# A change to a kernel

A Trainium2 kernel in Tile. Each change is traced through the code before it is run; then its result is given, and at the end why.

## The inputs

From the reference program:

~~~python
D_MODEL = 1024
BATCH = 1
SEQ = 512
DEPTH = 2
DEC_BATCH = 8
DEC_SEQ = 8
PAST_LEN = 4096
PAGE_SIZE = 128
D_MIX = D_MODEL
DN_HEAD_DIM = 128
DN_WIDTH = D_MIX // 2
DN_HEADS = DN_WIDTH // DN_HEAD_DIM
DN_CONV = 4
DN_CHUNK = 64
POOL_WINDOWS = (2, 4, 8, 16)
POOL_GROUPS = len(POOL_WINDOWS)
POOL_WIDTH = D_MIX // 4
POOL_GROUP_DIM = POOL_WIDTH // POOL_GROUPS
POOL_BUF = max(POOL_WINDOWS) - 1
SC_WIDTH = D_MIX - DN_WIDTH - POOL_WIDTH
SC_CONV = 3
D_FF = 2816
FFN_CONV = 3
EPS = 1e-6
SPLITS = (3 * DN_WIDTH, DN_WIDTH, DN_HEADS, DN_HEADS, POOL_WIDTH, SC_WIDTH, SC_WIDTH, SC_WIDTH)
D_IN = sum(SPLITS)
kernel_name = "hybrid_delta_pool_shortconv_decoder_step"
_drawn_inputs = setup_inputs
def setup_inputs(seed: int = 0) -> dict:
    key = jax.random.key(seed)
    ks = iter(jax.random.split(key, 32))
    def nrm(shape, scale=1.0):
        return jax.random.normal(next(ks), shape, jnp.float32) * scale
    dt = jnp.exp(jax.random.uniform(next(ks), (DEPTH, DN_HEADS), jnp.float32,
                                    minval=math.log(1e-3), maxval=math.log(1e-1)))
    return {
        "x_prompt": nrm((BATCH, SEQ, D_MODEL)),
        "x_sample": nrm((DEC_BATCH, DEC_SEQ, D_MODEL)),
        "state_delta": nrm((DEPTH, DEC_BATCH, DN_HEADS, DN_HEAD_DIM, DN_HEAD_DIM), 0.1),
        "state_delta_conv": nrm((DEPTH, DEC_BATCH, DN_CONV - 1, 3 * DN_WIDTH)),
        "state_pool": nrm((DEPTH, DEC_BATCH, POOL_BUF, POOL_WIDTH)),
        "state_sconv": nrm((DEPTH, DEC_BATCH, SC_CONV - 1, SC_WIDTH)),
        "state_ffn_conv": nrm((DEPTH, DEC_BATCH, FFN_CONV - 1, D_FF)),
        "norm_mix": 1.0 + nrm((DEPTH, D_MODEL), 0.05),
        "w_in": nrm((DEPTH, D_MODEL, D_IN), D_MODEL ** -0.5),
        "dn_conv_w": nrm((DEPTH, DN_CONV, 3 * DN_WIDTH), 0.5),
        "dn_a_log": jnp.log(jax.random.uniform(next(ks), (DEPTH, DN_HEADS), jnp.float32, minval=1.0, maxval=16.0)),
        "dn_dt_bias": dt + jnp.log(-jnp.expm1(-dt)),
        "dn_out_norm": 1.0 + nrm((DEPTH, DN_HEAD_DIM), 0.05),
        "pool_w": nrm((DEPTH, POOL_GROUPS, POOL_GROUP_DIM, POOL_GROUP_DIM), POOL_GROUP_DIM ** -0.5),
        "pool_scale": 0.5 + nrm((DEPTH, POOL_WIDTH), 0.1),
        "sconv_w": nrm((DEPTH, SC_CONV, SC_WIDTH), 0.5),
        "w_out": nrm((DEPTH, D_MIX, D_MODEL), D_MIX ** -0.5),
        "norm_ffn": 1.0 + nrm((DEPTH, D_MODEL), 0.05),
        "w_ffn_gate": nrm((DEPTH, D_MODEL, D_FF), D_MODEL ** -0.5),
        "ffn_conv_w": nrm((DEPTH, FFN_CONV, D_FF), 0.5),
        "w_ffn_up": nrm((DEPTH, D_MODEL, D_FF), D_MODEL ** -0.5),
        "w_ffn_down": nrm((DEPTH, D_FF, D_MODEL), D_FF ** -0.5),
        "final_norm": 1.0 + nrm((D_MODEL,), 0.05),
    }
def setup_inputs(seed=0):
    import zlib
    import numpy as np
    out = dict(_drawn_inputs(seed))
    spreads = {}
    factors = {}
    for name, (base, spread) in spreads.items():
        noise = np.random.default_rng([zlib.crc32(name.encode()), seed]).standard_normal(out[name].shape)
        drawn = base * np.exp(spread * noise) if base else spread * noise
        out[name] = __import__('jax').numpy.asarray(drawn.astype(out[name].dtype))
    for name, factor in factors.items():
        out[name] = (out[name] * factor).astype(out[name].dtype)
    return out
~~~

## The kernel

This version passes the check below. Parts that the changes do not touch are left out, as marked.

~~~python
from contextlib import ExitStack
import numpy as np
import concourse.bass as bass
import concourse.tile as tile
from concourse import mybir
F32 = mybir.dt.float32
F32R = mybir.dt.float32r
F16 = mybir.dt.float16
I32 = mybir.dt.int32
AF = mybir.ActivationFunctionType
ALU = mybir.AluOpType
L = 2
D = 1024
KT = D // 128
NP_TOK = 512
SB, ST = 8, 8
NT = NP_TOK + SB * ST
HC = NT // 2
# ... lines 19 to 24 left out
HALVES = ((0, HC), (HC, NT))
# ... lines 26 to 71 left out
class _Weights:
    def __init__(self, nc, pool, order, loads, splits, bufs):
        self.nc, self.pool, self.order = nc, pool, order
        self.loads, self.splits, self.bufs = loads, splits, bufs
        self.raw, self.parts = {}, {}
# ... lines 77 to 81 left out
        self.raw[i] = r
    def _split(self, i):
        nk = self.order[i][1]
        r = self.raw.pop(i)
        hi = self.pool.tile([128, 4, 128], F32R, tag="whi", name=f"whi{i}", bufs=self.bufs)
# ... lines 87 to 95 left out
    def need(self, i):
        n = len(self.order)
        while self.ns < min(n, i + self.splits + 1):
            while self.nl < min(n, self.ns + 1):
                self._load(self.nl)
                self.nl += 1
            self._split(self.ns)
            self.ns += 1
            while self.nl < min(n, self.ns + self.loads):
                self._load(self.nl)
                self.nl += 1
        return self.parts[i]
class _Trunk:
    MG = 2
# ... lines 110 to 115 left out
    def add(self, gen, when=None, tail=False):
        s = dict(gen=gen, when=when, tail=tail, done=False, due=self.t)
        self.streams.append(s)
        return s
    def _advance(self, s):
# ... lines 121 to 124 left out
        try:
            d = next(s["gen"])
# ... lines 127 to 139 left out
    def tick(self):
        for _ in range(self.burst):
# ... lines 142 to 144 left out
    def drain(self, *ss):
        while not all(s["done"] for s in ss):
            assert self._round(lambda s: True)
    def finish(self, s):
        while not s["done"]:
            assert self._advance(s)
    def flush(self):
        while self._round(lambda s: s["tail"]):
            pass
    def psum(self, name="ps"):
        return self.pps.tile([128, 512], F32, tag="ps", name=name, bufs=8)
    def small(self, n, name, bufs=2, dt=F32):
        return self.psm.tile([128, n], dt, tag=f"{name}", name=name, bufs=bufs)
    def c(self, n, p=128, lo=0, hi=None):
        a, b = _C[n]
        return self.const[0:p, a + lo:(b if hi is None else a + hi)]
    def p(self, l, n, lo=0, hi=None):
        a, b = _P[n]
        return self.prm[l][:, a + lo:(b if hi is None else a + hi)]
# ... lines 164 to 171 left out
    def rsqrt(self, v, n, name):
        V = self.nc.vector
        y = self.small(n, name + "_y")
        xh = self.small(n, name + "_xh")
        t = self.small(n, name + "_t")
        V.tensor_scalar(out=y.bitcast(I32), in0=v.bitcast(I32), scalar1=-0.5, scalar2=1597463007.0,
                        op0=ALU.mult, op1=ALU.add)
        V.tensor_scalar(out=xh, in0=v, scalar1=-0.5, scalar2=None, op0=ALU.mult)
        for _ in range(3):
            V.tensor_tensor(out=t, in0=y, in1=y, op=ALU.mult)
            V.tensor_tensor(out=t, in0=t, in1=xh, op=ALU.mult)
            V.scalar_tensor_tensor(out=y, in0=t, scalar=1.5, in1=y, op0=ALU.add, op1=ALU.mult)
        return y
    def mm3(self, out, w, kk, x, k, cols, start, stop):
        hi, lo = w
        xh, xl = x
        a, b = cols
        self.mm(out, hi[:, kk, :], xh[:, k, a:b], start=start, stop=False)
        self.mm(out, hi[:, kk, :], xl[:, k, a:b], start=False, stop=False)
        self.mm(out, lo[:, kk, :], xh[:, k, a:b], start=False, stop=stop)
    def group(self, g, x, evac, between=None):
# ... lines 193 to 200 left out
        ps = {}
# ... lines 202 to 205 left out
        def run(mi, pi, hs):
            w = self.W.need(piece(mi, pi))
            for kk, k in enumerate(ks[pi]):
                for h in hs:
                    self.mm3(get(mi, h)[:, 0:HC], w, kk, x, k, HALVES[h], k == k0, k == k1)
# ... lines 211 to 226 left out
        else:
            for h in (0, 1):
# ... lines 229 to 236 left out
                else:
                    for mi, m in enumerate(ms):
                        for pi in range(np_):
                            run(mi, pi, (h,))
# ... lines 241 to 246 stand in the diff
        if k == 0:
            nc.scalar.activation(out=self.sqacc[:, a:b], in_=xr[:, k, a:b], func=AF.Square)
        else:
            sq = self.pns.tile([128, HC], F32, tag="nsq", name="nsq", bufs=2)
# ... lines 251 to 257 stand in the diff
        ps = self.psum()
        for i, o in enumerate((0, 128, HC - 128)):
            self.mm(ps[:, 2 * i:2 * i + 2], self.sqacc[:, t0 + o:t0 + o + 128], self.c("ones", hi=2))
        v = self.small(3, "nv")
        V.tensor_scalar(out=v, in0=ps[:, 0:6].rearrange("p (a b) -> p a b", b=2)[:, :, 0],
                        scalar1=1.0 / D, scalar2=EPS, op0=ALU.mult, op1=ALU.add)
        r = self.rsqrt(v, 3, "n")
        dg = self.pns.tile([128, HC], F32, tag="ndg", name="ndg", bufs=1)
        for i in range(3):
            w = min(128, HC - 128 * i)
            V.tensor_scalar(out=dg[:, 128 * i:128 * i + w], in0=self.c("ident", lo=128 - w, hi=128),
                            scalar1=r[:, i:i + 1], scalar2=None, op0=ALU.mult)
        yield 2.5
# ... lines 271 to 295 stand in the diff
        n = 1
        for d in shape:
            n *= d
        words = n // 2 if dt == F16 else n
        key = (region, name)
        if key not in self.places:
            spots = []
            for _ in range(bufs):
                for t in range(len(self.regions[region])):
                    if self.used.get((region, t), 0) + words <= self.sizes[region]:
                        o = self.used.get((region, t), 0)
                        self.used[region, t] = o + words
                        spots.append((t, o))
# ... lines 309 to 323 left out
    def temp(self, name="tmp"):
        return self.ptm.tile([128, 711], F32, tag="tmp", name=name, bufs=5)
    def pad(self, name="pad"):
        return self.ptm.tile([128, 603], F32, tag="pad", name=name, bufs=2)
    def sample_view(self, t, pad, n0, n):
        s = pad + NP_TOK
        return t[:, s:s + SB * (pad + ST)].rearrange("p (b e) -> p b e", e=pad + ST)[:, :, n0:n0 + n]
# ... lines 331 to 333 left out
    def put_half(self, t, pad, h, ps, op):
        if h == 0:
            op(t[:, pad:pad + HC], ps[:, 0:HC], (0, HC))
        else:
# ... lines 338 to 343 stand in the diff
        nc.scalar.activation(out=out[:, 0:n], in_=t[:, 0:n], func=AF.Copy, scale=w[:, 0:1])
        yield 0.8
        for i in range(1, pad + 1):
            nc.vector.scalar_tensor_tensor(out=out[:, 0:n], in0=t[:, i:i + n], scalar=w[:, i:i + 1], in1=out[:, 0:n],
                                           op0=ALU.mult, op1=ALU.add)
    def conv_sample(self, t, pad):
        s = NP_TOK + pad
        return t[:, s:s + SB * (pad + ST)].rearrange("p (b e) -> p b e", e=pad + ST)[:, :, 0:ST]
    @staticmethod
    def seq(t, a=NP_TOK, b=NT):
        return t[..., a:b].rearrange("p (b e) -> p b e", e=ST)
    def mixer(self, l, xn, groups):
        nc, V = self.nc, self.nc.vector
        self.l = l
        pm = self.pm
        self.KQ = self.bigtile("KQ", F32)
        self.VZ = self.bigtile("VZ", F32)
        K, Q, Vv, Z = self.KQ[:, 0:4], self.KQ[:, 4:8], self.VZ[:, 0:4], self.VZ[:, 4:8]
        self.K, self.Q, self.V, self.Z = K, Q, Vv, Z
        st = {}
        for n, w in (("conv", (12, SB, 3)), ("pool", (2, SB, 15)), ("sconv", (2, SB, 2))):
            st[n] = pm.tile([128, *w], F32, tag="st" + n, name="st" + n)
            nc.gpsimd.dma_start(out=st[n], in_=self.a["st_" + n][l])
        pst = {n: pm.tile([128, *w], F32, tag="pst" + n, name="pst" + n)
               for n, w in (("conv", (12, 3)), ("pool", (2, 15)), ("sconv", (2, 2)))}
        ready = self.ready = dict(k=False, q=False, v=False, z=False, gates=False, rq=False)
# ... lines 370 to 377 stand in the diff
        def qkv(m, h, ps):
            if h == 0:
# ... lines 380 to 386 stand in the diff
            yield 0.5
            keep("conv", m, t, 3)
            cv = self.temp("cv")
            n = NP_TOK + SB * 11
            yield from self.conv(t, 3, cv, self.p(l, "cw", 4 * m, 4 * m + 4))
            yield 2.2
            th = self.temp("th")
            nc.scalar.activation(out=th[:, 0:n], in_=cv[:, 0:n], func=AF.Tanh, scale=0.5)
            yield 0.8
            dst = (K, Q, Vv)[m // 4][:, m % 4]
            V.scalar_tensor_tensor(out=dst[:, 0:NP_TOK], in0=th[:, 0:NP_TOK], scalar=1.0, in1=cv[:, 0:NP_TOK],
                                   op0=ALU.add, op1=ALU.mult)
            V.scalar_tensor_tensor(out=self.seq(dst), in0=self.conv_sample(th, 3), scalar=1.0,
                                   in1=self.conv_sample(cv, 3), op0=ALU.add, op1=ALU.mult)
            if m < 8:
                yield 1.0
                sq = self.temp("sq")
                nc.scalar.activation(out=sq[:, 0:NT], in_=dst, func=AF.Square)
# ... lines 405 to 408 left out
            elif m == 11:
                ready["v"] = True
                nc.gpsimd.dma_start(out=self.o["p_conv"][l], in_=pst["conv"])
                nc.gpsimd.dma_start(out=self.o["s_conv"][l], in_=st["conv"])
        def zgate(m, h, ps):
# ... lines 414 to 423 stand in the diff
            j = m - 16
            if h == 0:
                self.drain(self.s_v)
# ... lines 427 to 433 stand in the diff
            yield 0.6
            keep("pool", j, e, 15)
            n = 711
            src = e
            for w in ((1,) if j == 0 else (1, 2, 4)):
                s = self.temp(f"ps{w}")
                a = 2 * w - 1
                V.tensor_tensor(out=s[:, a:n], in0=src[:, a:n], in1=src[:, a - w:n - w], op=ALU.add)
                src = s
                yield 0.8
            w = 2 if j == 0 else 8
            t = self.temp("pt")
            V.scalar_tensor_tensor(out=t[:, 15:n], in0=src[:, 15 - w:n - w], scalar=self.c("wsel", lo=j, hi=j + 1),
                                   in1=src[:, 15:n], op0=ALU.mult, op1=ALU.add)
            yield 0.8
            d = self.temp("pd")
            V.scalar_tensor_tensor(out=d[:, 15:n], in0=t[:, 15:n], scalar=self.c("winv", lo=j, hi=j + 1),
                                   in1=e[:, 15:n], op0=ALU.mult, op1=ALU.subtract)
            f = self.small(15, "pf")
            V.tensor_tensor(out=f, in0=t[:, 15:30], in1=self.c("ptab", lo=15 * j, hi=15 * j + 15), op=ALU.mult)
            V.tensor_tensor(out=d[:, 15:30], in0=f, in1=e[:, 15:30], op=ALU.subtract)
# ... lines 455 to 461 left out
        def sconv(m, h, ps):
            j, kind = (m - 18) // 3, (m - 18) % 3
            a, b = HALVES[h]
# ... lines 465 to 471 stand in the diff
                    self.fill_pads(cur["cx"], 2, st["sconv"][:, j])
                t, sx = cur["cx"], cur["sx"]
                def mul(dst, src, cols):
                    y = sx[:, cols[0]:cols[1]]
                    if cols[0] == NP_TOK:
                        y = y.rearrange("p (b e) -> p b e", e=ST)
                    V.tensor_tensor(out=dst, in0=src, in1=y, op=ALU.mult)
                self.put_half(t, 2, h, ps, mul)
                if h == 1:
# ... lines 481 to 487 stand in the diff
            else:
                sc = cur["sc"]
                dst = Vv[:, 2 + j]
                if h == 0:
                    V.tensor_tensor(out=dst[:, 0:HC], in0=ps[:, 0:HC], in1=sc[:, 0:HC], op=ALU.mult)
                else:
                    n = NP_TOK - HC
                    V.tensor_tensor(out=dst[:, HC:NP_TOK], in0=ps[:, 0:n], in1=sc[:, HC:NP_TOK], op=ALU.mult)
# ... lines 496 to 501 stand in the diff
                self.add(zgate(m, h, ps), tail=True)
            elif m < 18:
                pool(m, h, ps)
            else:
                self.add(sconv(m, h, ps), tail=True)
        self.xn = xn
# ... lines 508 to 516 left out
        wraw = pm.tile([128, KT, 8], F32, tag="wab", name="wab")
# ... lines 518 to 520 left out
        for gi, g in enumerate(groups):
            if gi == 0:
                self.group(g, xn, evac, self.boundary)
                self.regions["X"] = [self.px.tile([128, KT * NT], F32, name="vs", tag="x")]
                if l == 0:
                    V.tensor_copy(self.identr, self.c("ident"))
                    for j in range(L):
# ... lines 528 to 537 left out
            else:
                self.group(g, xn, evac)
    def pool_out(self, j, d, h):
        l = self.l
        pw = self.p(l, "pw", 128 * j, 128 * j + 128)
        ps = self.psum()
        if h == 0:
            self.mm(ps[:, 0:HC], pw, d[:, 15:15 + HC])
        else:
            n = NP_TOK - HC
            self.mm(ps[:, 0:n], pw, d[:, 15 + HC:15 + NP_TOK])
            self.mm(ps[:, n:HC], pw, self.sample_view(d, 15, 15, ST))
        a, b = HALVES[h]
        self.nc.scalar.activation(out=self.V[:, j, a:b], in_=ps[:, 0:HC], func=AF.Copy,
                                  scale=self.p(l, "pscale", j, j + 1))
    def sumsq(self, m, sq):
# ... lines 554 to 563 left out
        ps = self.psum()
        for c in range(5):
            a, b = 128 * c, min(NT, 128 * c + 128)
            self.mm(ps[0:b - a, 2 * c:2 * c + 2], sq[:, a:b], self.c("ones", hi=2))
# ... lines 568 to 572 left out
    def gates(self, l):
        nc, V, S = self.nc, self.nc.vector, self.nc.scalar
        pm = self.pm
        w = pm.tile([128, KT, 16], F32R, tag="wabs", name="wabs")
        S.activation(out=w[:, :, 0:8], in_=self.wab, func=AF.Copy)
        V.tensor_tensor(out=w[:, :, 8:16], in0=self.wab, in1=w[:, :, 0:8].bitcast(F32), op=ALU.subtract)
        yield self.lat
        abf = self.temp("abf")
        for a, b in HALVES:
            ps = self.psum()
            for k in range(KT):
# ... lines 584 to 590 stand in the diff
            a, b = 128 * c, min(NT, 128 * c + 128)
            self.mm(ps[0:b - a, 8 * c:8 * c + 8], abf[0:16, a:b], self.c("sel", 16))
        ab = self.small(40, "ab", bufs=1)
        nc.gpsimd.memset(ab, 0.0)
# ... lines 595 to 601 left out
        S.activation(out=ea, in_=self.p(l, "alog"), func=AF.Exp)
        x = self.small(20, "gx", bufs=1)
        V.tensor_tensor(out=x, in0=av, in1=self.p(l, "dtb"), op=ALU.add)
        th = self.small(20, "gth", bufs=1)
        S.activation(out=th, in_=bv, func=AF.Tanh, scale=0.5)
        ax = self.small(20, "gax", bufs=1)
        S.activation(out=ax, in_=x, func=AF.Abs)
        e = self.small(20, "ge", bufs=1)
        S.activation(out=e, in_=ax, func=AF.Exp, scale=-1.0)
        den = self.small(20, "gden", bufs=1)
        V.tensor_scalar(out=den, in0=e, scalar1=2.0, scalar2=None, op0=ALU.add)
        V.reciprocal(out=den, in_=den)
        s = self.small(20, "gs", bufs=1)
        V.tensor_tensor(out=s, in0=e, in1=den, op=ALU.mult)
        w = self.small(20, "gw", bufs=1)
        V.tensor_tensor(out=w, in0=s, in1=s, op=ALU.mult)
        q = self.small(20, "gq", bufs=1)
        V.tensor_scalar(out=q, in0=w, scalar1=1.0 / 17, scalar2=None, op0=ALU.mult)
        for n in (15, 13, 11, 9, 7, 5, 3):
            V.scalar_tensor_tensor(out=q, in0=q, scalar=1.0 / n, in1=w, op0=ALU.add, op1=ALU.mult)
        V.scalar_tensor_tensor(out=q, in0=q, scalar=1.0, in1=s, op0=ALU.add, op1=ALU.mult)
        V.tensor_scalar(out=x, in0=x, scalar1=0.0, scalar2=None, op0=ALU.max)
        V.scalar_tensor_tensor(out=x, in0=q, scalar=2.0, in1=x, op0=ALU.mult, op1=ALU.add)
        g = self.small(20, "g", bufs=1)
        V.scalar_tensor_tensor(out=g, in0=x, scalar=-1.0, in1=ea, op0=ALU.mult, op1=ALU.mult)
        self.beta = self.small(20, "beta", bufs=1)
        V.tensor_scalar(out=self.beta, in0=th, scalar1=0.5, scalar2=0.5, op0=ALU.mult, op1=ALU.add)
        yield self.lat
        ps = self.psum()
# ... lines 631 to 640 left out
        S.activation(out=self.egc, in_=self.gc, func=AF.Exp)
    def knorm(self, l):
        nc, V = self.nc, self.nc.vector
        self.c1 = self.small(20, "c1", bufs=1)
        V.tensor_scalar(out=self.c1, in0=self.beta, scalar1=0.5, scalar2=None, op0=ALU.mult)
        self.c2 = self.small(20, "c2", bufs=1)
        V.scalar_tensor_tensor(out=self.c2, in0=self.beta, scalar=-1.0, in1=self.egc, op0=ALU.mult, op1=ALU.mult)
        v = self.small(20, "kv", bufs=1)
        V.tensor_scalar(out=v, in0=self.ssk, scalar1=4.0 * EPS, scalar2=None, op0=ALU.add)
        r = self.rsqrt(v, 20, "kr")
        yield self.lat
        for h in range(NH):
# ... lines 653 to 656 left out
            nc.tensor.transpose(p1[:, 0:64], r[0:64, 16 + h:17 + h].to_broadcast([64, 128]), self.c("ident", 64, hi=64))
            self.t += 0.55
            k = self.K[:, h]
            V.tensor_tensor(out=k[:, 0:NP_TOK], in0=k[:, 0:NP_TOK], in1=p0, op=ALU.mult)
            V.tensor_tensor(out=k[:, NP_TOK:NT], in0=k[:, NP_TOK:NT], in1=p1[:, 0:64], op=ALU.mult)
# ... lines 662 to 664 left out
        V = self.nc.vector
        v = self.small(20, "qv", bufs=1)
        V.tensor_scalar(out=v, in0=self.ssq, scalar1=4.0 * EPS, scalar2=None, op0=ALU.add)
        r = self.rsqrt(v, 20, "qr")
        self.rq = self.small(20, "rq", bufs=1)
        V.tensor_scalar(out=self.rq, in0=r, scalar1=128.0 ** -0.5, scalar2=None, op0=ALU.mult)
        self.rq2 = self.small(20, "rq2", bufs=1)
        V.scalar_tensor_tensor(out=self.rq2, in0=self.rq, scalar=1.0 / 128, in1=self.rq, op0=ALU.mult, op1=ALU.mult)
        return
        yield
    def tri(self, l, pr, par, chunks):
        nc, V, S = self.nc, self.nc.vector, self.nc.scalar
# ... lines 677 to 679 left out
        for c in chunks:
# ... lines 681 to 687 left out
            idn = self.c("ident", n, hi=n)
# ... lines 689 to 800 left out
    def vtrans(self, l):
        nc = self.nc
        for c in (4, 0, 1, 2, 3):
# ... lines 804 to 809 left out
            for h in range(NH):
                nc.scalar.activation(out=vc[0:n, h], in_=ps[0:n, 128 * h:128 * h + 128], func=AF.Copy,
                                     scale=self.c1[0:n, 4 * c + h:4 * c + h + 1])
            self.vc[c] = vc
            yield self.lat
    def outnorm(self, l, c, hs, ov, junk):
        nc, V, S, T = self.nc, self.nc.vector, self.nc.scalar, self.nc.tensor
# ... lines 817 to 827 left out
        V.tensor_tensor(out=v, in0=ms, in1=self.rq2[:, r:r + nh], op=ALU.mult)
        V.tensor_scalar(out=v, in0=v, scalar1=EPS, scalar2=None, op0=ALU.add)
        f = self.rsqrt(v, nh, nm)
        V.tensor_tensor(out=f, in0=f, in1=self.rq[:, r:r + nh], op=ALU.mult)
        V.tensor_tensor(out=ov[0:n], in0=ov[0:n], in1=f[0:n].unsqueeze(2).to_broadcast([n, nh, 128]), op=ALU.mult)
# ... lines 833 to 835 left out
        ps = self.psum()[:, 0:nh * n].rearrange("p (h i) -> p h i", i=n)
# ... lines 837 to 839 left out
        V.scalar_tensor_tensor(out=z, in0=ps, scalar=self.onorm[l], in1=z, op0=ALU.mult, op1=ALU.mult)
    def delta(self, l):
        nc, V, S, T = self.nc, self.nc.vector, self.nc.scalar, self.nc.tensor
        ident = self.c("ident")
        def tl(name, bufs=1):
# ... lines 845 to 848 left out
        for c in range(4):
# ... lines 850 to 898 left out
            self.s_out.append(s)
            yield 1.6
    def sample(self, l):
        nc, V, S, T = self.nc, self.nc.vector, self.nc.scalar, self.nc.tensor
        pm = self.pm
        n = SB * ST
# ... lines 905 to 909 left out
        def tl(name, bufs=1):
            return self.carve(name, (1, 128), F32, bufs, "S")[0:n]
# ... lines 912 to 929 left out
        for h in range(NH):
# ... lines 931 to 935 left out
            pv = ps[:, 0:128].rearrange("p (e b t) -> p e b t", e=2, t=ST)
            kq = self.KQ.rearrange("p (e h) t -> p e h t", e=2)[:, :, h, NP_TOK:NT]
            for b in range(SB):
                self.mm(pv[:, :, b, :], st[h][:, b], kq[:, :, ST * b:ST * b + ST])
            self.t += 1.4
            T.transpose(ps[0:n, 384:512], self.K[:, h, NP_TOK:NT], ident)
            kd = tl("skd", 2)
            S.activation(out=kd[:, 0], in_=ps[0:n, 384:512], func=AF.Copy,
                         scale=ek[0:n, 2 * SB + h % 2:2 * SB + h % 2 + 1])
            sk = self.carve("sk", (2, n), region="S")
            S.activation(out=sk, in_=ps[:, 0:128].rearrange("p (e t) -> p e t", e=2), func=AF.Copy)
# ... lines 947 to 952 left out
            S.activation(out=ov[:, 0], in_=ps[0:n, 256:384], func=AF.Copy, scale=self.egc[0:n, r:r + 1])
# ... lines 954 to 956 left out
            S.activation(out=vp[:, 0], in_=ps[0:n, 0:128], func=AF.Copy)
# ... lines 958 to 960 left out
            self.s_out.append(self.add(self.outnorm(l, 4, [h], ov, rh)))
            self.s_out.append(self.add(update(h, st[h], kd, vp)))
# ... lines 963 to 969 left out
    def plan(self):
        a = self.a
        MG = self.MG
        k8 = [[0, 1, 2, 3], [4, 5, 6, 7]]
        phases, order = [], []
        def phase(name, l, ap, groups):
            out = []
            for ms, ks, mode in groups:
                out.append(dict(ms=ms, ks=ks, mode=mode, piece0=len(order)))
                mp = [(m, p) for m in ms for p in range(len(ks))] if mode in ("normal", "splitm") else \
                    [(m, p) for p in range(len(ks)) for m in ms]
                for m, p in mp:
                    order.append((ap(m, ks[p]), len(ks[p])))
            phases.append((name, l, out))
        for l in range(L):
# ... lines 985 to 990 left out
            for g, (j0, j1) in enumerate(FGS):
                ms = list(range(2 * j0, 2 * j1))
                first = [(ms[0:MG], k8, "split")] if g == 0 else [([m], k8, "normal") for m in ms[0:MG]]
                phase(f"gu{g}", l, lambda m, ks: a["w_gu"][l, m][:, ks[0]:ks[-1] + 1, :],
                      first + [([m], k8, "normal") for m in ms[MG:]])
# ... lines 996 to 1001 left out
                phase(f"dn{g}", l, lambda m, ks, j=j0: a["w_dn"][l, m][:, j + ks[0]:j + ks[-1] + 1, :], gr)
        self.phases = phases
        return order
# ... lines 1005 to 1011 stand in the diff
        E = ctx.enter_context
        self.pc = E(tc.tile_pool(name="const", bufs=1))
        self.psm = E(tc.tile_pool(name="small", bufs=2))
        self.pw = E(tc.tile_pool(name="w", bufs=2))
        self.pns = E(tc.tile_pool(name="norm", bufs=2))
        self.pbig = E(tc.tile_pool(name="big", bufs=4))
        self.px = E(tc.tile_pool(name="x", bufs=1))
        self.pm = E(tc.tile_pool(name="mix", bufs=1))
        self.ptm = E(tc.tile_pool(name="temp", bufs=2))
        self.pps = E(tc.tile_pool(name="psum", bufs=8, space=bass.MemoryType.PSUM))
        dram = E(tc.tile_pool(name="spill", bufs=1, space=bass.MemoryType.DRAM))
# ... lines 1023 to 1028 stand in the diff
        def residual():
            return self.px.tile([128, KT, NT], F32, name="xr", tag="x")
        pool = self.pm
        xr = residual()
        self.const = self.pc.tile([128, NCONST], F32, name="consts")
        self.prm = [self.pc.tile([128, NPARAM], F32, name=f"prm{l}") for l in range(L)]
        c0 = _C["tu"][0]
        nc.scalar.dma_start(out=self.const[:, 0:c0], in_=a["consts"][:, 0:c0])
        for h, (t0, t1) in enumerate(HALVES):
            for k in range(0, KT, 2):
                (nc.sync if k % 4 else nc.scalar).dma_start(
                    out=xr[:, k:k + 2, t0:t1], in_=a["x"][k:k + 2, :, t0:t1].rearrange("k p t -> p k t"))
        self.W.prefetch()
# ... lines 1042 to 1054 stand in the diff
        ph = iter(self.phases)
        for l in range(L):
            name, _, groups = next(ph)
            self.regions["M"] = [self.px.tile([128, KT * NT], F32, name=f"m{j}", tag=t) for j, t in enumerate(("hh", "hl"))]
            self.regions["S"] = [self.pm.tile([128, self.sizes["S"]], F32, name="ms", tag="ms")]
            self.mixer(l, xn, groups)
            oh, ol = self.bigtile("oh"), self.bigtile("ol")
            def split(k):
                src = self.VZ[:, k - 4 if k >= 4 else k + 4]
                S.activation(out=oh[:, k], in_=src, func=AF.Copy)
                V.tensor_tensor(out=ol[:, k], in0=src, in1=oh[:, k].bitcast(F32), op=ALU.subtract)
# ... lines 1066 to 1069 left out
            def between(pi):
                if pi == 1:
                    self.flush()
                    while any(not s["done"] for s in self.s_out):
# ... lines 1074 to 1076 left out
                    scope["xr"] = residual()
                    for k in range(KT):
                        nc.gpsimd.dma_start(out=scope["xr"][:, k, :], in_=xsrc[k])
            xn = (None, None)
            box = {}
            def evac_out(m, h, ps):
                self.add(out_tail(m, h, ps), tail=True)
            def out_tail(m, h, ps):
                xr = scope["xr"]
# ... lines 1086 to 1097 stand in the diff
            xr = scope["xr"]
            xn = box["xn"]
            stf = pool.tile([128, FT, SB, 2], F32, name="stf", tag="stf")
            nc.gpsimd.dma_start(out=stf, in_=a["st_ffn"][l])
            pstf = pool.tile([128, FT, 2], F32, name="pstf", tag="pstf")
            hh = self.px.tile([128, FM, NT], F32R, name="hh", tag="hh")
            hl = self.px.tile([128, FM, NT], F32R, name="hl", tag="hl")
            cur = {}
            nf = NP_TOK + SB * 10
            def evac_gu(m, h, ps):
                j, up = m // 2, m % 2
                if not up:
                    if h == 0:
# ... lines 1111 to 1117 stand in the diff
                    self.add(up_tail(j, h, ps), lambda: (j, "s") in cur, tail=True)
            def gate_tail(j, t):
                yield 0.6
                nc.gpsimd.tensor_copy(pstf[:, j, :], t[:, NP_TOK:NP_TOK + 2])
                nc.gpsimd.tensor_copy(stf[:, j], self.sample_view(t, 2, ST, 2))
                cv = self.temp("gcv")
                yield from self.conv(t, 2, cv, self.p(l, "fw", 3 * j, 3 * j + 3))
                yield 1.6
                th = self.temp("gth")
                S.activation(out=th[:, 0:nf], in_=cv[:, 0:nf], func=AF.Tanh, scale=0.5)
# ... lines 1128 to 1147 stand in the diff
                    V.tensor_tensor(out=hl[:, jj], in0=p[:, 0:NT], in1=hh[:, jj].bitcast(F32), op=ALU.subtract)
            last_g = len(FGS) - 1
            def dn_tail(g, m, h, ps):
                c0, c1 = HALVES[h]
                V.scalar_tensor_tensor(out=xr[:, m, c0:c1], in0=ps[:, 0:HC], scalar=0.5, in1=xr[:, m, c0:c1],
                                       op0=ALU.mult, op1=ALU.add)
                if g < last_g:
                    return
# ... lines 1156 to 1172 stand in the diff
                    self.group(gr, xn, evac_gu, self.boundary if g == 0 and gi == 0 else None)
                if g == last_g:
                    nc.gpsimd.dma_start(out=self.o["p_ffn"][l], in_=pstf)
                    nc.gpsimd.dma_start(out=self.o["s_ffn"][l], in_=stf)
                _, _, groups = next(ph)
# ... lines 1178 to 1181 left out
            if l + 1 < L:
                xn = box["xn"]
                xsrc = spill
            else:
                self.drain(*self.s_norm)
# ... lines 1187 to 1189 left out
_OUTS = [("y", (KT, 128, NT)), ("p_delta", (L, 128, NH, 128)), ("p_conv", (L, 128, 12, 3)), ("p_pool", (L, 128, 2, 15)),
         ("p_sconv", (L, 128, 2, 2)), ("p_ffn", (L, 128, FT, 2)), ("s_delta", (L, NH, 128, SB, 128)),
         ("s_conv", (L, 128, 12, SB, 3)), ("s_pool", (L, 128, 2, SB, 15)), ("s_sconv", (L, 128, 2, SB, 2)),
         ("s_ffn", (L, 128, FT, SB, 2))]
def _pack(i):
    i = {k: np.asarray(v) for k, v in i.items()}
    a = {}
    x = np.concatenate([i["x_prompt"].reshape(NP_TOK, D), i["x_sample"].reshape(SB * ST, D)])
    a["x"] = x.T.reshape(KT, 128, NT)
# ... lines 1199 to 1204 left out
    sx, sb, sc = (w[:, :, 2312 + 256 * j:2568 + 256 * j] for j in range(3))
    s = [t[:, :, 128 * j:128 * j + 128] for j in range(2) for t in (sx, sc, sb)]
    a["w_in"] = tiles(np.concatenate([k, q, v, z, pin] + s, axis=2))
    a["w_ab"] = ab.reshape(L, KT, 128, 8).transpose(0, 2, 1, 3)
    a["w_out"] = tiles(i["w_out"])
    g, u = tiles(i["w_ffn_gate"]), tiles(i["w_ffn_up"])
    a["w_gu"] = np.stack([g, u], axis=2).reshape(L, 2 * FT, 128, KT, 128)
# ... lines 1212 to 1216 left out
    sd = i["state_delta_conv"].reshape(L, SB, 3, 3, 512)[:, :, :, kqv].reshape(L, SB, 3, 1536)
# ... lines 1218 to 1222 left out
    p = np.zeros((L, 128, NPARAM), np.float32)
    def put(n, v):
        p[:, :, _P[n][0]:_P[n][1]] = v
    def cols(t):
        return t.reshape(L, -1, 128).transpose(0, 2, 1)
# ... lines 1228 to 1230 left out
    put("gmix", cols(i["norm_mix"]))
    put("gffn", cols(i["norm_ffn"]))
    put("gfin", np.broadcast_to(i["final_norm"].reshape(8, 128).T, (L, 128, 8)))
    put("cw", taps(i["dn_conv_w"].reshape(L, 4, 3, 512)[:, :, kqv].reshape(L, 4, 1536)))
    put("alog", np.broadcast_to(np.tile(i["dn_a_log"], (1, 5))[:, None, :], (L, 128, 20)))
    put("dtb", np.broadcast_to(np.tile(i["dn_dt_bias"], (1, 5))[:, None, :], (L, 128, 20)))
    put("onorm", i["dn_out_norm"][:, :, None])
    put("pscale", cols(i["pool_scale"]))
    put("sw", taps(i["sconv_w"]))
    put("fw", taps(i["ffn_conv_w"]))
    bd = np.zeros((L, 128, 2, 128), np.float32)
# ... lines 1242 to 1244 left out
    put("pw", bd.reshape(L, 128, 256))
# ... lines 1246 to 1248 left out
def _unpack(r):
    y = r["y"].reshape(D, NT).T
# ... lines 1251 to 1256 left out
    def conv(t):
        t = feat(t)
        return t.reshape(t.shape[:3] + (3, 512))[:, :, :, kqv].reshape(t.shape)
    outs = (y[:NP_TOK].reshape(1, NP_TOK, D), y[NP_TOK:].reshape(SB, ST, D),
            r["p_delta"].transpose(0, 2, 1, 3)[:, None], conv(r["p_conv"]), feat(r["p_pool"]), feat(r["p_sconv"]),
            feat(r["p_ffn"]), r["s_delta"].transpose(0, 3, 1, 2, 4), conv(r["s_conv"]), feat(r["s_pool"]),
            feat(r["s_sconv"]), feat(r["s_ffn"]))
    return tuple(np.ascontiguousarray(t) for t in outs)
def kernel(**inputs):
    import concourse.bacc as bacc
    from concourse.bass_utils import run_bass_kernel_spmd
# ... lines 1268 to 1277 left out
    return _unpack({n: np.asarray(res[f"out_{n}_dram"]) for n, _ in _OUTS})
~~~

## The check

Each version is built for the chip and then run in the instruction-level simulator with its race detector on. The run must end, and the outputs must be finite and agree with the reference within bounds. A version can fail by a data race, a semaphore race, a deadlock, NaN or inf, wrong values, a read of memory that it has not written, or a refusal by the build. The simulator fills memory that was never written with NaN and refuses most reads of bytes that still belong to an earlier tile. Tile gives a tile its slot at its first write; tiles of one tag take their slots in the order in which the code first writes them, while other ready work may be reordered; a deadlock over slots is found when the kernel is built.

## Change 1, to the kernel above

~~~diff
--- before.py
+++ after.py
@@ -241,6 +241,13 @@
                         evac(m, h, ps[mi, h])
                 if between:
                     between(h + 2)
+    def raw(self, xr, g, k, h, dst):
+        a, b = HALVES[h]
+        hi = dst[0][:, k, a:b]
+        self.nc.scalar.activation(out=hi, in_=xr[:, k, a:b], func=AF.Copy, scale=g[:, k:k + 1])
+        yield 0.4
+        self.nc.vector.scalar_tensor_tensor(out=dst[1][:, k, a:b], in0=xr[:, k, a:b], scalar=g[:, k:k + 1],
+                                            in1=hi.bitcast(F32), op0=ALU.mult, op1=ALU.subtract)
     def square(self, xr, k, h):
         a, b = HALVES[h]
         nc = self.nc
@@ -251,7 +258,7 @@
             nc.scalar.activation(out=sq, in_=xr[:, k, a:b], func=AF.Square)
             yield 0.7
             nc.vector.tensor_tensor(out=self.sqacc[:, a:b], in0=self.sqacc[:, a:b], in1=sq, op=ALU.add)
-    def norm(self, xr, g, h, dst, out=None):
+    def norm(self, h, xr=None, g=None, out=None):
         nc, V = self.nc, self.nc.vector
         yield 0.6
         t0 = HALVES[h][0]
@@ -271,25 +278,16 @@
         R = self.psum()
         self.mm(R[:, 0:HC], self.c("ones", hi=1).to_broadcast([128, 128]), dg)
         a, b = HALVES[h]
-        pend = []
-        def low():
-            k, xn = pend.pop(0)
-            V.tensor_tensor(out=dst[1][:, k, a:b], in0=xn, in1=dst[0][:, k, a:b].bitcast(F32), op=ALU.subtract)
+        if out is None:
+            nc.scalar.activation(out=self.R[:, a:b], in_=R[:, 0:HC], func=AF.Copy)
+            return
         yield 0.3
         for k in range(KT):
-            xn = self.pns.tile([128, HC], F32, tag="nx", name="nx", bufs=3)
-            V.scalar_tensor_tensor(out=xn, in0=xr[:, k, a:b], scalar=g[:, k:k + 1], in1=R[:, 0:HC],
+            y = self.temp("y")
+            V.scalar_tensor_tensor(out=y[:, 0:HC], in0=xr[:, k, a:b], scalar=g[:, k:k + 1], in1=R[:, 0:HC],
                                    op0=ALU.mult, op1=ALU.mult)
-            if out is not None:
-                nc.gpsimd.dma_start(out=out[k, :, a:b], in_=xn)
-            else:
-                nc.scalar.activation(out=dst[0][:, k, a:b], in_=xn, func=AF.Copy)
-                pend.append((k, xn))
-            if len(pend) > 1 or (pend and k == KT - 1):
-                low()
+            nc.sync.dma_start(out=out[k, :, a:b], in_=y[:, 0:HC])
             yield 0.4
-        while pend:
-            low()
     def bigtile(self, name, dt=F32R):
         return self.pbig.tile([128, KT, NT], dt, tag="big", name=name, bufs=4)
     def carve(self, name, shape, dt=F32, bufs=1, region="M"):
@@ -338,6 +336,11 @@
             n = NP_TOK - HC
             op(t[:, pad + HC:pad + NP_TOK], ps[:, 0:n], (HC, NP_TOK))
             op(self.sample_view(t, pad, pad, ST), ps[:, n:HC].rearrange("p (b e) -> p b e", e=ST), (NP_TOK, NT))
+    def scaled(self, dst, src, cols):
+        r = self.R[:, cols[0]:cols[1]]
+        if cols[0] == NP_TOK:
+            r = self.seq(self.R)
+        self.nc.vector.tensor_tensor(out=dst, in0=src, in1=r, op=ALU.mult)
     def conv(self, t, pad, out, w):
         nc = self.nc
         n = NP_TOK + SB * (pad + ST)
@@ -370,8 +373,6 @@
         self.ssk, self.ssq = None, None
         cur = {}
         done = {"kq": 0}
-        def copy(dst, src, _):
-            nc.scalar.activation(out=dst, in_=src, func=AF.Copy)
         def keep(name, j, t, pad):
             nc.gpsimd.tensor_copy(pst[name][:, j, :], t[:, NP_TOK:NP_TOK + pad])
             nc.gpsimd.tensor_copy(st[name][:, j], self.sample_view(t, pad, ST, pad))
@@ -380,7 +381,7 @@
                 cur["t", m] = self.pad("pad")
                 self.fill_pads(cur["t", m], 3, st["conv"][:, m])
             t = cur["t", m]
-            self.put_half(t, 3, h, ps, copy)
+            self.put_half(t, 3, h, ps, self.scaled)
             if h == 1:
                 self.add(qkv_tail(m, t), tail=True)
         def qkv_tail(m, t):
@@ -414,10 +415,12 @@
             j = m - 12
             a, b = HALVES[h]
             th = self.temp("zth")
-            nc.scalar.activation(out=th[:, 0:HC], in_=ps[:, 0:HC], func=AF.Tanh, scale=0.5)
+            z = Z[:, j, a:b]
+            self.scaled(z, ps[:, 0:HC], (a, b))
             yield 0.6
-            V.scalar_tensor_tensor(out=Z[:, j, a:b], in0=th[:, 0:HC], scalar=1.0, in1=ps[:, 0:HC],
-                                   op0=ALU.add, op1=ALU.mult)
+            nc.scalar.activation(out=th[:, 0:HC], in_=z, func=AF.Tanh, scale=0.5)
+            yield 0.6
+            V.scalar_tensor_tensor(out=z, in0=th[:, 0:HC], scalar=1.0, in1=z, op0=ALU.add, op1=ALU.mult)
             if j == 3 and h == 1:
                 ready["z"] = True
         def pool(m, h, ps):
@@ -427,7 +430,7 @@
                 cur["p"] = self.temp("pe")
                 self.fill_pads(cur["p"], 15, st["pool"][:, j])
             e = cur["p"]
-            self.put_half(e, 15, h, ps, copy)
+            self.put_half(e, 15, h, ps, self.scaled)
             if h == 1:
                 self.add(pool_tail(j, e), tail=True)
         def pool_tail(j, e):
@@ -465,7 +468,9 @@
             if kind == 0:
                 if h == 0:
                     cur["sx"] = self.temp("sx")
-                nc.scalar.activation(out=cur["sx"][:, a:b], in_=ps[:, 0:HC], func=AF.Copy)
+                t = cur["sx"][:, a:b]
+                self.scaled(t, ps[:, 0:HC], (a, b))
+                V.tensor_tensor(out=t, in0=t, in1=self.R[:, a:b], op=ALU.mult)
             elif kind == 1:
                 if h == 0:
                     cur["cx"] = self.pad("cx")
@@ -481,7 +486,11 @@
                     yield 1.0
                     keep("sconv", j, t, 2)
                     cur["sc"] = self.temp("sc")
-                    yield from self.conv(t, 2, cur["sc"], self.p(l, "sw", 3 * j, 3 * j + 3))
+                    sc = cur["sc"]
+                    yield from self.conv(t, 2, sc, self.p(l, "sw", 3 * j, 3 * j + 3))
+                    V.tensor_tensor(out=sc[:, 0:NP_TOK], in0=sc[:, 0:NP_TOK], in1=self.R[:, 0:NP_TOK], op=ALU.mult)
+                    V.tensor_tensor(out=self.conv_sample(sc, 2), in0=self.conv_sample(sc, 2), in1=self.seq(self.R),
+                                    op=ALU.mult)
                     if j == 1:
                         nc.gpsimd.dma_start(out=self.o["p_sconv"][l], in_=pst["sconv"])
                         nc.gpsimd.dma_start(out=self.o["s_sconv"][l], in_=st["sconv"])
@@ -496,6 +505,7 @@
                     V.tensor_tensor(out=self.seq(dst), in0=ps[:, n:HC].rearrange("p (b e) -> p b e", e=ST),
                                     in1=self.conv_sample(sc, 2), op=ALU.mult)
         def evac(m, h, ps):
+            self.finish(self.s_norm[h])
             if m < 12:
                 qkv(m, h, ps)
             elif m < 16:
@@ -584,7 +594,7 @@
                 for x in self.xn:
                     self.mm(ps[0:16, 0:HC], w[:, k, :], x[:, k, a:b], start=k == 0 and x is self.xn[0],
                             stop=k == KT - 1 and x is self.xn[1])
-            S.activation(out=abf[0:16, a:b], in_=ps[0:16, 0:HC], func=AF.Copy)
+            V.tensor_tensor(out=abf[0:16, a:b], in0=ps[0:16, 0:HC], in1=self.R[0:16, a:b], op=ALU.mult)
             yield self.lat
         ps = self.psum()
         for c in range(5):
@@ -1005,7 +1015,6 @@
     def boundary(self, h):
         if h in (0, 1):
             self.flush()
-            self.finish(self.s_norm[h])
     def build(self):
         nc, tc, ctx, a = self.nc, self.tc, self.ctx, self.a
         V, S = nc.vector, nc.scalar
@@ -1023,6 +1032,7 @@
         spill = dram.tile([KT, 128, NT], F32, name="spill")
         E(tc.manual_schedule())
         self.W = _Weights(nc, self.pw, self.plan(), 2, 2, 2 * self.MG + 2)
+        self.R = self.pns.tile([128, NT], F32, name="rn", tag="rn", bufs=1)
         self.sqacc = self.pns.tile([128, NT], F32, name="sqacc", tag="sqacc", bufs=1)
         self.places, self.used, self.regions = {}, {}, {}
         self.sizes = dict(M=KT * NT, X=KT * NT, S=1152)
@@ -1042,13 +1052,15 @@
         nc.scalar.dma_start(out=self.prm[0], in_=a["params"][0])
         nc.scalar.dma_start(out=self.const[:, c0:], in_=a["consts"][:, c0:])
         nc.scalar.dma_start(out=self.prm[1], in_=a["params"][1])
-        self.s_norm = []
         xn = (self.bigtile("xh"), self.bigtile("xl"))
-        for h in (0, 1):
+        def start(h):
             for k in range(KT):
-                for _ in self.square(xr, k, h):
-                    pass
-            self.s_norm.append(self.add(self.norm(xr, self.p(0, "gmix"), h, xn)))
+                yield from self.raw(xr, self.p(0, "gmix"), k, h, xn)
+            for k in range(KT):
+                yield from self.square(xr, k, h)
+            yield from self.norm(h)
+        self.W.need(0)
+        self.s_norm = [self.add(start(h)) for h in (0, 1)]
         self.identr = self.pc.tile([128, 128], F16, name="identr")
         self.onorm = [self.pc.tile([128, 1], F32, name=f"onorm{l}") for l in range(L)]
         xsrc = a["x"]
@@ -1086,12 +1098,14 @@
                 c0, c1 = HALVES[h]
                 V.tensor_tensor(out=xr[:, m, c0:c1], in0=xr[:, m, c0:c1], in1=ps[:, 0:HC], op=ALU.add)
                 yield 0.6
+                if m == 0 and h == 0:
+                    box["xn"] = (self.bigtile("fh"), self.bigtile("fl"))
+                yield from self.raw(xr, self.p(l, "gffn"), m, h, box["xn"])
                 yield from self.square(xr, m, h)
                 if m == 7:
                     if h == 0:
-                        box["xn"] = (self.bigtile("fh"), self.bigtile("fl"))
                         self.s_norm = [None, None]
-                    self.s_norm[h] = self.add(self.norm(xr, self.p(l, "gffn"), h, box["xn"]))
+                    self.s_norm[h] = self.add(self.norm(h))
             _, _, groups = next(ph)
             for gi, g in enumerate(groups):
                 self.group(g, (oh, ol), evac_out, between if gi == 0 else None)
@@ -1111,7 +1125,8 @@
                         cur[j, "t"] = self.pad("gpad")
                         self.fill_pads(cur[j, "t"], 2, stf[:, j])
                     t = cur[j, "t"]
-                    self.put_half(t, 2, h, ps, lambda d, s, _: S.activation(out=d, in_=s, func=AF.Copy))
+                    self.finish(self.s_norm[h])
+                    self.put_half(t, 2, h, ps, self.scaled)
                     if h == 1:
                         self.add(gate_tail(j, t), tail=True)
                 else:
@@ -1128,20 +1143,18 @@
                 yield 0.8
                 V.scalar_tensor_tensor(out=cv[:, 0:nf], in0=th[:, 0:nf], scalar=1.0, in1=cv[:, 0:nf],
                                        op0=ALU.add, op1=ALU.mult)
-                cur[j, "s"] = cv
+                V.tensor_tensor(out=th[:, 0:NP_TOK], in0=cv[:, 0:NP_TOK], in1=self.R[:, 0:NP_TOK], op=ALU.mult)
+                V.tensor_tensor(out=self.seq(th), in0=self.conv_sample(cv, 2), in1=self.seq(self.R), op=ALU.mult)
+                cur[j, "s"] = th
             def up_tail(j, h, ps):
                 s = cur[j, "s"]
                 jj = j - [f[0] for f in FGS if f[0] <= j][-1]
                 if h == 0:
                     cur[j, "p"] = self.temp("gp")
                 p = cur[j, "p"]
-                if h == 0:
-                    V.tensor_tensor(out=p[:, 0:HC], in0=ps[:, 0:HC], in1=s[:, 0:HC], op=ALU.mult)
-                else:
-                    n = NP_TOK - HC
-                    V.tensor_tensor(out=p[:, HC:NP_TOK], in0=ps[:, 0:n], in1=s[:, HC:NP_TOK], op=ALU.mult)
-                    V.tensor_tensor(out=self.seq(p), in0=ps[:, n:HC].rearrange("p (b e) -> p b e", e=ST),
-                                    in1=self.conv_sample(s, 2), op=ALU.mult)
+                a, b = HALVES[h]
+                V.tensor_tensor(out=p[:, a:b], in0=ps[:, 0:HC], in1=s[:, a:b], op=ALU.mult)
+                if h == 1:
                     yield 0.8
                     S.activation(out=hh[:, jj], in_=p[:, 0:NT], func=AF.Copy)
                     yield 0.8
@@ -1156,17 +1169,16 @@
                 if l + 1 < L and h == 1:
                     nc.gpsimd.dma_start(out=spill[m], in_=xr[:, m, :])
                 yield 0.6
+                if l + 1 < L:
+                    if m == 0 and h == 0:
+                        box["xn"] = (self.bigtile("xh"), self.bigtile("xl"))
+                    yield from self.raw(xr, self.p(l + 1, "gmix"), m, h, box["xn"])
                 yield from self.square(xr, m, h)
                 if m == 7:
                     if h == 0:
                         self.s_norm = [None, None]
-                        if l + 1 < L:
-                            box["xn"] = (self.bigtile("xh"), self.bigtile("xl"))
-                    if l + 1 < L:
-                        gen = self.norm(xr, self.p(l + 1, "gmix"), h, box["xn"])
-                    else:
-                        gen = self.norm(xr, self.p(0, "gfin"), h, None, self.o["y"])
-                    self.s_norm[h] = self.add(gen)
+                    self.s_norm[h] = self.add(self.norm(h) if l + 1 < L else
+                                              self.norm(h, xr, self.p(0, "gfin"), self.o["y"]))
             for g in range(len(FGS)):
                 _, _, groups = next(ph)
                 for gi, gr in enumerate(groups):
~~~

### Trace

1. Hunks, in order.
- New `raw`: ScalarE writes `dst[0]` (the high part of x·g), then after `yield 0.4` VectorE writes `dst[1]`.
- `norm`: loses its `dst` and `nx` tiles. It copies PSUM `R` to `self.R`, or for the final output uses `temp("y")` and a sync DMA.
- `scaled`: multiplies a PSUM source by `self.R`.
- `qkv`, `zgate`, `pool`, `sconv`, `gates` and the gate/up tails apply R after the matmul.
- `evac` and `evac_gu`: gain `self.finish(self.s_norm[h])`. `boundary` loses it.
- `build`: adds the `rn` tile. A generator `start(h)` replaces the eager squares.
- `out_tail` and `dn_tail`: the `big` pair is allocated at m == 0, h == 0.

2. Algebra of the deferred scale. R is one factor per token, so (x·g)W·R equals the old product. qkv and pool scale before their convolution and windows, as needed. In `sconv`, kind 0 gives x·R·R, and kind 1 multiplies raw c by it, giving (cR)(xR). Kind 2 multiplies raw b by a convolution result that carries one R. The FFN gate is scaled in `t`, and `th` carries R for the raw up product. The numbers are right.

3. Do the shapes agree? HC = 288. For h = 0, `scaled` gets (0, 288). For h = 1 it gets (288, 512), then (512, 576), where `self.seq(self.R)` is [128, 8, 8] and matches `sample_view(t, pad, pad, ST)`. `zgate` passes (288, 576), plain. `conv_sample(sc, 2)` spans 514:594 and its last used column is 514+70+7 = 591, inside the 592 columns convolved. In `gates`, `self.R[0:16, a:b]` and `ps[0:16, 0:HC]` both have 288 columns. Each of these VectorE instructions has one PSUM tensor, within the Trainium skill's PSUM page limit of one PSUM input. Shapes hold.

4. Space. `nx` gave up 3·288·4 = 3456 bytes per partition and `rn` takes 576·4 = 2304. The total falls.

5. Could the earlier `big` allocation take a live slot? In first-write order: xh 0, xl 1, KQ 2, VZ 3, then oh and ol in 0 and 1, fh and fl in 2 and 3. `fh` is first written after the m = 0, h = 0 output is evacuated. That sum needs every `oh` and `ol` column, so the `split(k)` reads of VZ precede it, and `between(1)` loops over `self.s_out` for the readers of K. The next `xh`, `xl` return to slots 0 and 1, whose readers ended in the output projection. The stream of m = 0, h = 0 is added first, so it fills `box["xn"]` first. This closes.

6. Is `self.R` overwritten while an old reader is pending? The mixer's readers (qkv, z, pool, sconv, gates) feed `oh`/`ol`, and the FFN's feed `hh`/`hl`, before the norm that rewrites R is added. No overlap shows.

7. Who now guarantees that xn is emitted before the matmuls read it, at the inner layer boundaries? `out_tail` is added with `tail=True`, and `raw` runs inside it. `boundary(h)` calls `self.flush()`, which is `while self._round(lambda s: s["tail"])`. That drives those tails to their end, so `fh`/`fl` are written before the gate and up matmuls. The line that adds `dn_tail` is left out.

8. The same question for layer 0. Removed block: `for _ in self.square(...)` ran eagerly, the old `norm(..., xn)` stream wrote xh and xl, and `boundary` did `self.finish(self.s_norm[h])` before that half's matmuls. Now the only writer of the first pair is `yield from self.raw(xr, self.p(0, "gmix"), k, h, xn)` inside `start(h)`, added by
`self.s_norm = [self.add(start(h)) for h in (0, 1)]`.
The signature `add(self, gen, when=None, tail=False)` gives these streams `tail=False`, and `add` only appends; it does not advance the generator.

9. What drives `start(0)` before the first matmul? `self.W.need(0)` stands before the add and handles weights only. The following printed lines allocate `identr` and `onorm`, set `xsrc` and `ph`, and enter `mixer`, which adds state tiles and DMAs. Then comes `self.group(g, xn, evac, self.boundary)`. `boundary(0)` flushes only streams whose `tail` is true, so `start(0)` is skipped. The new `self.finish(self.s_norm[h])` is in `evac`, which needs the completed PSUM sum and so follows all of that half's matmuls.

10. Can ticks rescue this? The bodies of `mm` and `_round` are partly left out. First trip: m 0, piece 0, k = 0, h = 0. `mm3` issues hi·`xh[:, 0, 0:288]`, then hi·`xl[:, 0, 0:288]`, then lo·xh. A tick before the first could write `xh[:, 0]`. `xl[:, 0]` lies behind `yield 0.4`, and the second matmul follows the first directly. A 288-column matmul takes about 288/2.4 = 120 ns warm or 240 ns cold by the TensorE page's gap formula; an fp32r rate is not stated there. Middle trip: k = 4 needs five raw steps of one yield each. The last, k = 7, needs eight. Pacing by yields gives no guarantee; a finish or drain would, and none is printed ahead of the matmuls.

11. Would tracked dependencies turn the order round? They follow code order, so a write traced after the read becomes a later write, not a producer. The matmul reads `xl` (or `xh`) before it has been written, and the tile has no slot before its first write. This is the first group of layer 0, so no older data stands in for it.

12. Remaining places. The new `self.finish` calls in `evac` write R before `scaled` reads it. The `gates` stream appears to start after group 0; its add line is left out. In `zgate`, `th` gets its slot at the later tanh write, and the read follows. The final norm's `y` goes through a sync DMA from SBUF, fp32 to fp32, which is legal.

13. Weighing. The arithmetic, shapes and slots hold. One fault comes at the very start: the layer 0 operand pair is produced by a non-tail stream, while the wait that forced it ahead of the matmuls was moved behind them. The unseen group and tick lines leave some room. The forecast is a read of a tile not yet written.

Verdict before the run: it reads memory that it has not written, or goes out of bounds (chance of passing: 27 in 100).

### Result

The version read memory that it had not written, or went out of bounds.

~~~text
RuntimeError: Attempt to read data for sbuf tensor xh_109 (id: 14) accessed memory that's uninitialized
~~~

## Trying a fix

Steps 8 and 9 found it. The message's `xh_109`, id 14, is likely layer 0's `xh`: its writer `raw` waits inside the non-tail `start(0)`, which `boundary(0)` skips, and `finish` stands only in `evac`, behind the matmuls. All `raw` steps must come before `group`.

~~~diff
--- before.py
+++ after.py
@@ -270,5 +270,5 @@
                         scalar1=1.0 / D, scalar2=EPS, op0=ALU.mult, op1=ALU.add)
         r = self.rsqrt(v, 3, "n")
-        dg = self.pns.tile([128, HC], F32, tag="ndg", name="ndg", bufs=1)
+        dg = self.pns.tile([128, HC], F32, tag="ndg", name="ndg", bufs=2)
         for i in range(3):
             w = min(128, HC - 128 * i)
@@ -1054,12 +1054,15 @@
         nc.scalar.dma_start(out=self.prm[1], in_=a["params"][1])
         xn = (self.bigtile("xh"), self.bigtile("xl"))
+        for h in (0, 1):
+            for k in range(KT):
+                for _ in self.raw(xr, self.p(0, "gmix"), k, h, xn):
+                    pass
         def start(h):
-            for k in range(KT):
-                yield from self.raw(xr, self.p(0, "gmix"), k, h, xn)
             for k in range(KT):
                 yield from self.square(xr, k, h)
             yield from self.norm(h)
         self.W.need(0)
-        self.s_norm = [self.add(start(h)) for h in (0, 1)]
+        first = self.add(start(0))
+        self.s_norm = [first, self.add(start(1), lambda: first["done"])]
         self.identr = self.pc.tile([128, 128], F16, name="identr")
         self.onorm = [self.pc.tile([128, 1], F32, name=f"onorm{l}") for l in range(L)]
~~~

Both halves of `xh` and `xl` are now written in code order before any matmul reads them; squares and norms stay deferred. Two norms may now overlap across the yield that holds `ndg`, so it gets a second slot of 1152 bytes, exactly what `nx` left after `rn`. In layer 0 the second stream also waits for the first, sparing `nsq`. The chief risks are the left-out `_advance` and `group`, and a later slot deadlock. Chance of passing: 77 in 100.

The patched version passed the check.

The run confirms the order for the first pair; it was not run on a chip. The patch cures the fault but over-orders: half 1's `raw` writes precede half 0's matmuls, though "must come before `group`" needs only each half before its own. "`finish` stands only in `evac`" is false: `evac_gu` has one too. The `first["done"]` wait and second `ndg` slot guess at left-out scheduling and are not proven.

## Why change 1 failed

A read takes its data from writes traced ahead of it: a dependency tracked in code order cannot make a later write the producer. In the passing kernel `boundary` ran `self.finish(self.s_norm[h])` ahead of each half's matmuls, and that stream wrote both parts.

The rule comes from the code and the message. A chip would be harmed too: its matmul would take whatever bytes lie there. Not run.

The trace in hindsight. Steps 8 and 9 decided it. Step 5 is false in "That sum needs every `oh` and `ol` column": the h = 0 sum reads columns 0 to 287 of 576 for each k; its order still holds, since each `split(k)` writes whole rows. Step 3 is false in "Each of these VectorE instructions has one PSUM tensor": the multiply on `conv_sample(sc, 2)` reads `sc` and `self.R`, both in SBUF; the limit of one PSUM input still holds. Step 9's reason does not carry "follows all of that half's matmuls": one `evac` needs only the sum of its own m. Step 10 rested on the left-out bodies of `mm` and `_round`; the result shows that ticks did not rescue the order. The message names `xh`, where step 10 leaned to `xl`. Step 12's `gates` start rested on a left-out line. The patched version passes, so the change's arithmetic holds in the simulator; its slots hold there with two for `ndg`, and the run does not show that one would do.

To carry over. When a change moves or drops a forced finish of a generator stream that stood before its readers, here the matmuls, list every tile that stream writes and find, for each one the readers need, the call that still drives the write ahead of its read.
